# A change to a kernel

A Trainium2 kernel in Tile for eight cores. Each change is traced through the code before it is run; then its result is given, and at the end why.

## The inputs

From the reference program:

~~~python
D_MODEL = 1024
BATCH = 1
SEQ = 512
DEPTH = 1
N_MEM = 256
D_MIX = D_MODEL
D_HGRN = D_MIX // 2
D_POOL = D_MIX - D_HGRN
HGRN_HEADS = 4
HGRN_HEAD_DIM = D_HGRN // HGRN_HEADS
CHUNK = 64
POOL_WINDOWS = (2, 4, 8, 16)
POOL_GROUPS = len(POOL_WINDOWS)
POOL_GROUP_DIM = D_POOL // POOL_GROUPS
D_IN_PROJ = 4 * D_HGRN + D_POOL
D_FF = ((8 * D_MODEL // 3 + 255) // 256) * 256
XA_HEADS = 4
XA_HEAD_DIM = D_MODEL // XA_HEADS
ALPHA = (2.0 * DEPTH) ** 0.25
BETA = (8.0 * DEPTH) ** -0.25
LN_EPS = 1e-5
RMS_EPS = 1e-6
kernel_name = "hymba_hgrn2_pool_macaron_deepnorm"
_drawn_inputs = setup_float32
def setup_float32(seed: int = 0) -> dict:
    key = jax.random.key(0)
    ks = jax.random.split(key, 26)
    L = DEPTH
    nrm = lambda k, shape, scale: jax.random.normal(k, shape, jnp.float32) * scale
    return {
        "x": nrm(ks[0], (BATCH, SEQ, D_MODEL), 1.0),
        "mem": nrm(ks[1], (BATCH, N_MEM, D_MODEL), 1.0),
        "w_ffn1_in": nrm(ks[2], (L, D_MODEL, 2 * D_FF), D_MODEL ** -0.5),
        "w_ffn1_out": nrm(ks[3], (L, D_FF, D_MODEL), BETA * D_FF ** -0.5),
        "ln1_g": 1.0 + nrm(ks[4], (L, D_MODEL), 0.02),
        "ln1_b": nrm(ks[5], (L, D_MODEL), 0.02),
        "w_mix_in": nrm(ks[6], (L, D_MODEL, D_IN_PROJ), D_MODEL ** -0.5),
        "hgrn_lb": nrm(ks[7], (L + 1, D_HGRN), 0.5),
        "hgrn_gnorm": 1.0 + nrm(ks[8], (L, HGRN_HEAD_DIM), 0.02),
        "pool_w": nrm(ks[9], (L, POOL_GROUPS, POOL_GROUP_DIM, POOL_GROUP_DIM), POOL_GROUP_DIM ** -0.5),
        "pool_scale": 1.0 + nrm(ks[10], (L, D_POOL), 0.1),
        "w_mix_out": nrm(ks[11], (L, D_MIX, D_MODEL), BETA * D_MIX ** -0.5),
        "ln2_g": 1.0 + nrm(ks[12], (L, D_MODEL), 0.02),
        "ln2_b": nrm(ks[13], (L, D_MODEL), 0.02),
        "xa_wq": nrm(ks[14], (L, D_MODEL, D_MODEL), D_MODEL ** -0.5),
        "xa_wk": nrm(ks[15], (L, D_MODEL, D_MODEL), D_MODEL ** -0.5),
        "xa_wv": nrm(ks[16], (L, D_MODEL, D_MODEL), BETA * D_MODEL ** -0.5),
        "xa_wo": nrm(ks[17], (L, D_MODEL, D_MODEL), BETA * D_MODEL ** -0.5),
        "ln3_g": 1.0 + nrm(ks[18], (L, D_MODEL), 0.02),
        "ln3_b": nrm(ks[19], (L, D_MODEL), 0.02),
        "w_ffn2_in": nrm(ks[20], (L, D_MODEL, 2 * D_FF), D_MODEL ** -0.5),
        "w_ffn2_out": nrm(ks[21], (L, D_FF, D_MODEL), BETA * D_FF ** -0.5),
        "ln4_g": 1.0 + nrm(ks[22], (L, D_MODEL), 0.02),
        "ln4_b": nrm(ks[23], (L, D_MODEL), 0.02),
    }
def setup_float32(seed=0):
    import zlib
    import numpy as np
    out = dict(_drawn_inputs(seed))
    spreads = {}
    factors = {'ln1_g': 2.789,
     'hgrn_lb': 5.199,
     'hgrn_gnorm': 22.901,
     'ln2_g': 2.862,
     'ln2_b': 2.712,
     'ln3_g': 2.884,
     'ln3_b': 2.806,
     'ln4_g': 7.951,
     'ln4_b': 8.21,
     'pool_scale': 3.48}
    for name, (base, spread) in spreads.items():
        noise = np.random.default_rng([zlib.crc32(name.encode()), seed]).standard_normal(out[name].shape)
        drawn = base * np.exp(spread * noise) if base else spread * noise
        out[name] = __import__('jax').numpy.asarray(drawn.astype(out[name].dtype))
    for name, factor in factors.items():
        out[name] = (out[name] * factor).astype(out[name].dtype)
    return out
def setup_inputs():
    return {k: jnp.asarray(v).astype(jnp.bfloat16) for k, v in setup_float32(0).items()}
~~~

## The kernel

This version passes the check below. Parts that the changes do not touch are left out, as marked.

~~~python
import numpy as np
import ml_dtypes
import concourse.bass as bass
from concourse import mybir
F32 = mybir.dt.float32
BF = mybir.dt.bfloat16
ACT = mybir.ActivationFunctionType
ALU = mybir.AluOpType
AX = mybir.AxisListType
G8 = [list(range(8))]
ALPHA = 2.0 ** 0.25
KT = [(0, 128), (128, 128), (256, 96)]
SMALL = [8, 4, 2, 1]
ROWS = 80
def input_shard_spec():
    c = ("core_a", "core_b", "hbm")
    h = ("core_a", "core_b")
    return {
        "w_ffn1_out": (None, c, None),
        "w_ffn2_out": (None, c, None),
        "hgrn_lb": (None, h),
        "pool_scale": (None, h),
        "pool_w": (None, h, None, None),
        "xa_wk": (None, None, h),
        "xa_wv": (None, None, h),
    }
def _level(n, m):
    s = np.arange(n)[:, None]
    t = np.arange(n)[None, :]
    tb = t % (2 * m)
    base = t - tb
    ref = base + m - 1
    fwd = (tb >= m) & (s > ref) & (s <= t)
    bwd = (tb < m) & (s > t) & (s <= ref)
    return (fwd | bwd).astype(np.float32)
def bc(ap, dim, n):
    shape = list(ap.shape)
    shape[dim] = n
    return ap.broadcast_to(shape)
# ... lines 40 to 63 left out
        def band(tile, off):
            tt = np.arange(128)[None, :] + 128 * tile
            ss = np.arange(128)[:, None] + 128 * (tile + off)
            b = ((tt - ss >= 0) & (tt - ss < w) & (ss >= 0)) / np.minimum(tt + 1, w)
            if off == 0:
                b = b - (tt == ss)
            return b.astype(np.float32)
# ... lines 71 to 75 left out
def kernel(tc, ins, outs):
# ... lines 77 to 80 left out
    NCONST = const_np.shape[1]
    ET = mybir.EngineType
# ... lines 83 to 87 left out
    ):
        def bank(shape=(128, 512), dt=F32):
            return ps.tile(list(shape), dt, tag="bank", name="bank")
        def mm(out, l, r, start, stop):
            return nc.tensor.matmul(out, l, r, start=start, stop=stop)
        def hold(later, earlier):
            tc.add_manual_dep(later.ins, earlier.ins.name,
                              mybir.DependencyInfo(mybir.DependencyClass.Sync, mybir.DependencyReason.DATA),
                              reason="keep the queue free for the exchanges")
        wz = sb.tile([128, 512], BF, name="wz")
# ... lines 98 to 101 left out
        scratch = ps1.tile([128, 512], F32, name="scratch")
        def warm(cols):
            while cols > 0:
                n = min(cols, 512)
                mm(scratch[:, 0:n], wz[:, 0:128], wz[:, 0:n], True, True)
                cols -= n
        load = nc.sync.dma_start
        const = sb.tile([128, NCONST], BF, name="const")
        nc.gpsimd.dma_start(out=const[:, 0:128], in_=const_d[:, 0:128])
        xbuf = sb.tile([128, 8, 1024], BF, name="xbuf", tag="xbuf")
        x_sb = [xbuf[:, t, :] for t in range(4)]
        xT = xbuf[:, 4:8, :].rearrange("p a b -> p (a b)").rearrange("p (k t) -> p k t", k=8)
        def load_x(t):
            load(out=x_sb[t], in_=ins["x"][0, 128 * t : 128 * t + 128, :])
        W = {}
        def alloc_w(i):
            W[i] = (sb.tile([128, 8, 352], BF, name=f"wg{i}", tag="wg"), sb.tile([128, 8, 352], BF, name=f"wu{i}", tag="wu"),
                    sb.tile([128, 3, 1024], BF, name=f"wo{i}", tag="wo"))
        alloc_w(1)
        def load_gu(i, k, n):
            wv = ins[f"w_ffn{i}_in"][0].rearrange("(k p) c -> p k c", p=128)
            return [load(out=W[i][q][:, k : k + n, :], in_=wv[:, k : k + n, bass.ds(pid_s * 352 + 2816 * q, 352)])
                    for q in range(2)]
        def load_wo(i):
            wo = ins[f"w_ffn{i}_out"]
            return [load(out=W[i][2][:, 0:2, :], in_=wo[0, 0:256, :].rearrange("(k p) c -> p k c", p=128)),
                    load(out=W[i][2][0:96, 2, :], in_=wo[0, 256:352, :])]
        load_x(0)
# ... lines 130 to 139 left out
        vec = sb.tile([ROWS, 128], BF, name="vec")
        for n, name in enumerate(["ln1_g", "ln1_b", "ln2_g", "ln2_b", "ln3_g", "ln3_b", "ln4_g", "ln4_b"]):
            nc.gpsimd.dma_start(out=vec[8 * n : 8 * n + 8, :], in_=ins[name][0].rearrange("(a b) -> a b", b=128))
        nc.gpsimd.dma_start(out=vec[66:67, :], in_=ins["hgrn_gnorm"][:, :])
        nc.gpsimd.dma_start(out=vec[67:68, :], in_=ins["pool_scale"][:, :])
        nc.gpsimd.dma_start(out=vec[64:66, :], in_=ins["hgrn_lb"][:, :])
        lbb = sb.tile([128, 2, 128], BF, name="lbb")
        for j in range(2):
            nc.gpsimd.dma_start(out=lbb[:, j, :], in_=bc(ins["hgrn_lb"][j : j + 1, :], 0, 128))
        wmix = sb.tile([128, 8, 8, 128], BF, name="wmix", tag="wmix")
        mv = ins["w_mix_in"][0].rearrange("(k p) c -> p k c", p=128)
        def load_mix(n):
            b = [1, 2, 4, 0, 3][n]
            return load(out=wmix[:, :, n, :], in_=mv[:, :, bass.ds((pid_s // 2) * 128 + b * 512, 128)])
        wk = sb.tile([128, 8, 256], BF, name="wk")
        wv_ = sb.tile([128, 8, 256], BF, name="wv")
        def load_xa(w, n):
            return load(out=w[:], in_=ins[n][0].rearrange("(k p) c -> p k c", p=128))
        mem_sb = sb.tile([128, 1024], BF, name="mem_sb")
        per = sb.tile([128, 640], BF, name="per")
        poolw = sb.tile([128, 128], BF, name="poolw")
        wmo = sb.tile([128, 2, 1024], BF, name="wmo")
        def cst(i, n=1):
            return const[:, i * 128 : (i + n) * 128]
        ident, ones, mean_m, hmean_m, prefix, suffix = (cst(i) for i in range(6))
        masks = const[:, 13 * 128 : 13 * 128 + 160]
        blk = const[:, 13 * 128 + 160 : 13 * 128 + 288]
        rows_m = const[:, 13 * 128 + 288 : 13 * 128 + 416]
        eps5 = sb.tile([128, 2], F32, name="eps5")
        nc.gpsimd.memset(eps5[:, 0:1], 1e-5)
        nc.gpsimd.memset(eps5[:, 1:2], 1e-6)
        nc.scalar.preload_act_table_set("silu_and_others")
        def transpose_x(ts):
            for k in (0, 4):
                for t in ts:
                    pt = bank((128, 4, 128), BF)
                    for i in range(4):
                        nc.tensor.transpose(pt[:, i, :], x_sb[t][:, (k + i) * 128 : (k + i + 1) * 128], ident)
                    copy = nc.vector.tensor_copy if t % 2 == 0 else nc.scalar.copy
                    copy(xT[:, k : k + 4, t * 128 : (t + 1) * 128], pt[:])
        cols = sb.tile([128, ROWS], F32, name="cols")
        FW = {(1, 0): 32, (1, 1): 32, (2, 0): 16, (2, 1): 16, (4, 0): 32, (4, 1): 16, (4, 2): 16}
        MB = {key_: 4 for key_ in FW}
        zrecv = {}
        for key_, w in MB.items():
            F = FW[key_]
            dims = [128, 8, F, w] if key_[0] == 4 else [128, 8, w, F]
            zrecv[key_] = [sb.tile(dims, BF, name=f"zr{key_[0]}_{key_[1]}_{j}") for j in range(8 // w)]
        hg1 = sb.tile([128, 2, 8, 256], BF, name="hg1")
        hg3 = [sb.tile([128, 8, 128], BF, name=f"hg3_{j}") for j in range(4)]
        kv = sb.tile([128, 8, 512], BF, name="kv")
        og = [sb.tile([4 * FW[(4, j)], 8, 256], BF, name=f"og{j}") for j in range(3)]
        shared = [t[:] for z in zrecv.values() for t in z] + [hg1[:]] + [t[:] for t in hg3] + [kv[:]]
        shared += [t[:] for t in og]
        NS = sum(len(z) for z in zrecv.values()) + 4 + 1 + 4 + 3
        with tc.collective(replica_groups=G8, shared_outs=shared, sems=NS) as cc:
            sem = iter(cc.sems)
            def exchange(dst, src, **kw):
                s = next(sem)
                inc = cc.remote_dma_broadcast_einops(dst, src, remote_sem=s, **kw)
                cc.wait_inc(s, inc, acquire=[dst])
            def scatter(key_, j, cuts):
                w = MB[key_]
                F = FW[key_]
                x_first = key_[0] == 4
                snd = sb.tile([128, 8, w, F], BF, name=f"zs{key_[0]}_{key_[1]}_{j}", tag=f"zs{w}_{F}_{j}" + ("b" if key_ == (2, 1) else ""))
                r = None
                snd = snd[:]
                if x_first:
                    snd = snd.rearrange("p s w f -> p s (w f)").rearrange("p s (f w) -> p s f w", w=w)
                for src, m0 in cuts:
                    m = src.shape[1]
                    dst = snd[:, :, :, m0 : m0 + m] if x_first else snd[:, :, m0 : m0 + m, :]
                    if x_first:
                        dst = (dst.rearrange("p s (a u) m -> p m s a u", a=2) if F == 32 else
                               dst.rearrange("p s u m -> p m s u"))
                    elif len(src.shape) == 5:
                        dst = dst.rearrange("p s m (a u) -> p m s a u", a=2)
                    else:
                        dst = dst.rearrange("p s m u -> p m s u")
                    if j == 0 if key_ == (4, 2) else m0 % 2 if m == 1 else m0 == 2 and key_[0] == 2:
                        r = nc.vector.tensor_copy(dst, src)
                    else:
                        r = nc.scalar.copy(dst, src)
                exchange(zrecv[key_][j][:], snd, rearrange="R p S m f -> S p R m f")
                return r
            def newton(y, v, t):
                I32 = mybir.dt.int32
                nc.vector.tensor_scalar(out=t.bitcast(I32), in0=v.bitcast(I32), scalar1=1, scalar2=None,
                                        op0=ALU.logical_shift_right)
                nc.vector.tensor_scalar(out=y.bitcast(I32), in0=t.bitcast(I32), scalar1=-1.0,
                                        scalar2=float(0x5F3759DF), op0=ALU.mult, op1=ALU.add)
                for _ in range(2):
                    nc.vector.tensor_tensor(t, y, y, ALU.mult)
                    nc.vector.scalar_tensor_tensor(out=t, in0=t, scalar=-0.5, in1=v, op0=ALU.mult, op1=ALU.mult)
                    nc.vector.scalar_tensor_tensor(out=y, in0=t, scalar=1.5, in1=y, op0=ALU.add, op1=ALU.mult)
            def reduce_ln(n, c, resid, scale, ah=None, on_act=True):
                pair = n == 2
                F = 32 if pair else FW[(n, c)]
                zr, w = zrecv[(n, c)], MB[(n, c)]
                zz = sb.tile([128, 8, 2, F], BF, name=f"zz{n}{c}", tag=f"zz{c}")
                for j in range(8 // w):
                    acc = bank((128, w, F))
                    ms = slice(w * j, w * j + w)
                    for hf in range(2 if pair else 1):
                        rs = list(range(hf, 8, 2)) if pair else list(range(8))
                        dst = acc[:, :, 16 * hf : 16 * hf + 16] if pair else acc[:]
                        for i, r in enumerate(rs):
                            mm(dst, ident, zr[j][:, r, :, :], i == 0, i == len(rs) - 1)
                    zo, ai, ri = zz[:, ms, 0, :], acc[:], resid[:, ms]
                    if len(resid.shape) == 4:
                        zo, ai = (t.rearrange("p k (a u) -> p k a u", a=2) for t in (zo, ai))
                    nc.vector.scalar_tensor_tensor(out=zo, in0=ai, scalar=scale, in1=ri, op0=ALU.mult, op1=ALU.add)
                    nc.scalar.square(zz[:, ms, 1, :], zz[:, ms, 0, :])
                    if j < 8 // w - 1:
                        yield
                yield
                s4 = sb.tile([128, 4, F], F32, name=f"s4_{n}{c}", tag=f"s4{c}")
                zc = sb.tile([128, 8, F], F32, name=f"zc{n}{c}", tag=f"zc{c}")
                hn = hn2[:, :, 32 * c : 32 * c + 32] if pair else sb.tile([128, 8, F], BF, name=f"hn{n}{c}", tag=f"hn{c}")
                g = bc(cols[:, 16 * (n - 1) : 16 * (n - 1) + 8].unsqueeze(2), 2, F)
                b = bc(cols[:, 16 * (n - 1) + 8 : 16 * n].unsqueeze(2), 2, F)
                if pair:
                    cs = slice(32 * c, 32 * c + 32)
                    sm = bank((128, F))
                    for k in range(8):
                        mm(sm[:], mean_m, zz[:, k, 0, :], k == 0, k == 7)
                    nc.vector.tensor_tensor(zc[:], zz[:, :, 0, :], bc(sm[:].unsqueeze(1), 1, 8), ALU.subtract)
                    nc.vector.tensor_tensor(zg2[:, :, cs], zc[:], g, ALU.mult)
                    nc.scalar.square(s4[:, 0, :], sm[:])
                    yield
                    sm = bank((128, F))
                    for k in range(8):
                        mm(sm[:], mean_m, zz[:, k, 1, :], k == 0, k == 7)
                    yield
                    nc.vector.tensor_tensor(s4[:, 1, :], sm[:], s4[:, 0, :], ALU.subtract)
                    nc.vector.tensor_scalar(out=s4[:, 1, :], in0=s4[:, 1, :], scalar1=0.0, scalar2=None, op0=ALU.max)
                    nc.scalar.activation(s4[:, 2, :], s4[:, 1, :], ACT.Ln, bias=eps5[:, 0:1])
                    nc.scalar.activation(y2[:, cs], s4[:, 2, :], ACT.Exp, scale=-0.5)
                    yield
                    nc.gpsimd.tensor_tensor(zc[:], zc[:], g, ALU.mult)
                    nc.gpsimd.tensor_tensor(zc[:], zc[:], bc(y2[:, cs].unsqueeze(1), 1, 8), ALU.mult)
                    nc.gpsimd.tensor_tensor(hn, zc[:], b, ALU.add)
                    yield
                    return
                sm = bank((128, F))
                st = bank((128, 2, F))
                for k in range(8):
                    mm(sm[:], mean_m, zz[:, k, 0, :], k == 0, k == 7)
                for k in range(8):
                    mm(st[:].rearrange("p a u -> p (a u)"), mean_m, zz[:, k].rearrange("p a u -> p (a u)"),
                       k == 0, k == 7)
                nc.scalar.square(s4[:, 0, :], st[:, 0, :])
                nc.vector.tensor_tensor(zc[:], zz[:, :, 0, :], bc(sm[:].unsqueeze(1), 1, 8), ALU.subtract)
                nc.vector.tensor_tensor(s4[:, 1, :], st[:, 1, :], s4[:, 0, :], ALU.subtract)
                y = s4[:, 2, :]
                if on_act:
                    nc.vector.tensor_scalar(out=s4[:, 1, :], in0=s4[:, 1, :], scalar1=0.0, scalar2=None, op0=ALU.max)
                    nc.scalar.activation(y, s4[:, 1, :], ACT.Ln, bias=eps5[:, 0:1])
                    nc.scalar.activation(y, y, ACT.Exp, scale=-0.5)
                else:
                    nc.vector.tensor_scalar(out=s4[:, 1, :], in0=s4[:, 1, :], scalar1=0.0, scalar2=1e-5,
                                            op0=ALU.max, op1=ALU.add)
                    newton(y, s4[:, 1, :], s4[:, 3, :])
                nc.vector.tensor_tensor(zc[:], zc[:], g, ALU.mult)
                if pair:
                    yield
                yield
                np_ = 2 if n == 1 else 1
                for p in range(np_):
                    kw = 8 // np_
                    sl = slice(kw * p, kw * p + kw)
                    nc.vector.tensor_tensor(zc[:, sl, :], zc[:, sl, :], bc(y.unsqueeze(1), 1, kw), ALU.mult)
                    nc.vector.tensor_tensor(hn[:, sl, :], zc[:, sl, :], b[:, sl, :], ALU.add)
                    if n == 1:
                        dst = hg1[:, c, sl, :].rearrange("p k (j r u) -> p (k j) r u", j=2, u=16)
                        src = hn[:, sl, :].rearrange("p k (j u) -> p (k j) u", j=2)
                        exchange(dst, src, repeat="R p q u -> S p q R u")
                yield
                if n == 1:
                    nc.vector.tensor_scalar(out=ah, in0=hn[:], scalar1=ALPHA, scalar2=None, op0=ALU.mult)
            acts, hns = {}, {}
            hn2 = sb.tile([128, 8, 64], BF, name="hn2")
            y2 = sb.tile([128, 64], F32, name="y2")
            def gate(n, c, i, m, g, u, t=slice(None)):
                a, sg = acts[(n, c)]
                r = nc.scalar.activation(sg[0:m, i, t], g, ACT.Silu)
                nc.vector.tensor_tensor(a[0:m, i, t], sg[0:m, i, t], u, ALU.mult)
                return r
            def alloc_act(n, c):
                N = 8 * FW[(n, c)]
                acts[(n, c)] = (sb.tile([128, 3, N], BF, name=f"act{n}{c}", tag=f"act{c}"),
                                sb.tile([128, 3, N], BF, name=f"sg{n}{c}", tag=f"sg{c}"))
            def gate_up_k(n, c, mov):
                wg, wu, _ = W[min(n, 2)]
                alloc_act(n, c)
                pg = [bank((128, 256)) for _ in KT]
                pu = [bank((128, 256)) for _ in KT]
                for k in range(8):
                    for i, (c0, m) in enumerate(KT):
                        mm(pg[i][0:m, :], wg[:, k, c0 : c0 + m], mov(k), k == 0, k == 7)
                        mm(pu[i][0:m, :], wu[:, k, c0 : c0 + m], mov(k), k == 0, k == 7)
                for i, (c0, m) in enumerate(KT):
                    gate(n, c, i, m, pg[i][0:m, :], pu[i][0:m, :])
            def gate_up_i(n, c, i, mov, t=None):
                if i == 0 and not t:
                    alloc_act(n, c)
                c0, m = KT[i]
                N = 8 * FW[(n, c)] if t is None else 128
                p = bank((128, 2, N))
                for q, w in enumerate(W[min(n, 2)][0:2]):
                    for k in range(8):
                        r = mov(k)
                        o = p[0:m, q, :]
                        if len(r.shape) == 3:
                            o = o.rearrange("p (r x) -> p r x", r=8)
                        mm(o, w[:, k, c0 : c0 + m], r, k == 0, k == 7)
                return gate(n, c, i, m, p[0:m, 0, :], p[0:m, 1, :],
                            slice(None) if t is None else slice(128 * t, 128 * t + 128))
            def down(n, c, hooks={}):
                wo = W[min(n, 2)][2]
                a = acts[(n, c)][0]
                w = MB[(n, c)]
                r = None
                F = FW[(n, c)]
                for j in range(8 // w):
                    cuts = []
                    mts = range(w * j, w * j + w) if n == 1 else range(j, 8, 2)
                    if F == 16:
                        pos = [bank((128, 1, 128)) for _ in mts]
                        for ks in ((0, 1), (2,)):
                            for q, mt in enumerate(mts):
                                for i in ks:
                                    m = KT[i][1]
                                    mm(pos[q][:, 0, :], wo[0:m, i, mt * 128 : (mt + 1) * 128], a[0:m, i, :], i == 0, i == 2)
                        cuts = [(po[:].rearrange("p m (s x) -> p m s x", s=8), q) for q, po in enumerate(pos)]
                    else:
                        for q, mt in enumerate(mts):
                            if q % 2 == 0:
                                po = bank((128, 2, 256))
                            for i, (c0, m) in enumerate(KT):
                                mm(po[:, q % 2, :], wo[0:m, i, mt * 128 : (mt + 1) * 128], a[0:m, i, :], i == 0, i == 2)
                            if q % 2:
                                o = po[:]
                                cuts.append((o.rearrange("p m (j s u) -> p m s j u", j=2, u=16), q - 1))
                            if mt in hooks:
                                hooks[mt]()
                    r = scatter((n, c), j, cuts)
                    if F == 16 and j in hooks:
                        hooks[j]()
                return r
            def out_proj(n, c, w, act):
                for j in range(2):
                    cuts = []
                    for m0 in (0, 2):
                        po = bank((128, 2, 128))
                        for q in range(2):
                            mt = 4 * j + m0 + q
                            for i in range(2):
                                mm(po[:, q, :], w[:, i, mt * 128 : (mt + 1) * 128], act[i], i == 0, i == 1)
                        cuts.append((po[:].rearrange("p m (s u) -> p m s u", u=16), m0))
                    r = scatter((n, c), j, cuts)
                return r
            def xmov(hf):
                return lambda k: xT[:, k, 256 * hf : 256 * hf + 256]
            load(out=mem_sb[:], in_=ins["mem"][0, bass.ds((pid_s % 2) * 128, 128), :])
            load_xa(wk, "xa_wk")
            load_mix(0)
            load_mix(1)
            EX = sb.tile([128, 4, 8, 128], BF, name="E")
            E, QL = EX[:, 0:2], EX[:, 2:4, 0:7]
            KL = sb.tile([128, 2, 8, 128], BF, name="KL")
            nc.vector.memset(QL[:, :, 0:3, :], 0.0)
            nc.vector.memset(KL[:, :, 0:3, :], 0.0)
            warm(2560)
            transpose_x((0, 1))
            gate_up_k(1, 0, xmov(0))
# ... lines 417 to 425 left out
            memT = sb.tile([128, 8, 128], BF, name="memT")
# ... lines 427 to 432 left out
            h0 = sb.tile([128, 8, 2, 32], BF, name="h0")
            for hf in range(2):
                nc.vector.tensor_scalar(
# ... lines 436 to 438 left out
                    scalar1=ALPHA, scalar2=None, op0=ALU.mult)
            pv = bank((128, ROWS), BF)
            nc.tensor.transpose(pv[:, 0:68], vec[0:68, :], ident[0:68, 0:68])
            nc.vector.tensor_copy(cols[:, 0:68], pv[:, 0:68])
            ah1 = sb.tile([128, 8, 2, 2, 16], BF, name="ah1")
            ah2 = sb.tile([128, 8, 64], BF, name="ah2")
            lbt = sb.tile([128, 3, 128], F32, name="lbt")
# ... lines 446 to 449 left out
            def own(k, t0=0, nt=256):
                return hg1[:, bass.ds(th, 1), k, t0 : t0 + nt].rearrange("p h t -> p (h t)")
            def prev(k, t0=0, nt=256):
                return hg1[:, 0, k, t0 : t0 + nt]
            e = sb.tile([128, 4, 128], F32, name="e", tag="e")
            l2 = sb.tile([128, 4, 128], F32, name="l2", tag="l2")
            la = sb.tile([128, 4, 128], F32, name="la", tag="la")
            kk = sb.tile([128, 4, 128], F32, name="kk", tag="kk")
            lf = sb.tile([128, 4, 128], BF, name="lf")
            key = sb.tile([128, 4, 128], BF, name="key")
            iv = sb.tile([128, 4, 256], BF, name="iv")
            def forget_mm(p):
                src = own if p else prev
                pf = bank((128, 2, 128))
                for t in range(2):
                    for k in range(8):
                        mm(pf[:, t, :], src(k, 128 * t, 128), wmix[:, k, 0, :], k == 0, k == 7)
                return pf
            def forget_log(p, pf):
                sl = slice(2 * p, 2 * p + 2)
                first = nc.scalar.activation(e[:, sl, :], pf[:], ACT.Exp, scale=-1.0)
                nc.vector.tensor_scalar(out=e[:, sl, :], in0=e[:, sl, :], scalar1=1e18, scalar2=None, op0=ALU.min)
                nc.scalar.activation(l2[:, sl, :], e[:, sl, :], ACT.Ln, bias=1.0)
                nc.vector.tensor_tensor(la[:, sl, :], e[:, sl, :], lb2, ALU.mult)
                nc.scalar.activation(la[:, sl, :], la[:, sl, :], ACT.Ln, bias=1.0)
                nc.vector.tensor_tensor(kk[:, sl, :], e[:, sl, :], olb2, ALU.mult)
                nc.vector.tensor_tensor(lf[:, sl, :], la[:, sl, :], l2[:, sl, :], ALU.subtract)
                return first
            def forget_key(p):
                sl = slice(2 * p, 2 * p + 2)
                nc.scalar.activation(l2[:, sl, :], l2[:, sl, :], ACT.Exp, scale=-1.0)
                nc.vector.tensor_tensor(key[:, sl, :], kk[:, sl, :], l2[:, sl, :], ALU.mult)
            def values_mm(p):
                src = own if p else prev
                piv = bank((128, 2, 256))
                for t in range(2):
                    for k in range(8):
                        mm(piv[:, t, :], src(k, 128 * t, 128), wmix[:, k, 1:3, :].rearrange("p n c -> p (n c)"),
                           k == 0, k == 7)
                return piv
            S0 = sb.tile([128, 128], BF, name="S0")
# ... lines 491 to 500 left out
            kvs = sb.tile([128, 512], BF, name="kvs")
# ... lines 502 to 523 left out
            flag = sb.tile([128, 1], F32, name="flag")
# ... lines 525 to 530 left out
            wq = sb.tile([128, 8, 1024], BF, name="wq", tag="xbuf")
            for k in range(0, 8, 2):
                load(out=wq[:, k : k + 2, :], in_=ins["xa_wq"][0, 128 * k : 128 * k + 256, :].rearrange("(k p) c -> p k c", p=128))
            qg = sb.tile([128, 2, 256], F32, name="qg", tag="qg")
            sqg = sb.tile([128, 2, 256], BF, name="sqg")
            pqg = [bank((128, 256)) for _ in range(2)]
            def qg_mm(n):
                for k in range(8):
                    mm(pqg[n][:], wmix[:, k, 3 + n, :], own(k), k == 0, k == 7)
                nc.scalar.activation(qg[:, n], pqg[n][:], ACT.Exp, scale=-1.0)
            def cap(n):
                nc.vector.tensor_scalar(out=qg[:, n], in0=qg[:, n], scalar1=1e18, scalar2=None, op0=ALU.min)
            def sig(n):
                nc.scalar.activation(qg[:, n], qg[:, n], ACT.Ln, bias=1.0)
                nc.scalar.activation(qg[:, n], qg[:, n], ACT.Exp, scale=-1.0)
            def gated(n):
                nc.vector.tensor_tensor(sqg[:, n], pqg[n][:], qg[:, n], ALU.mult)
            qs = sqg[:, 0, :]
            def exponents(j):
                pa, pb = bank((128, 4, 128)), bank((128, 4, 128))
                mm(pa[:].rearrange("p a b -> p (a b)"), lf[:, 2 + j, :], cst(6, 4), True, True)
                mm(pb[:, 0:3, :].rearrange("p a b -> p (a b)"), lf[:, 2 + j, :], cst(10, 3), True, True)
                mm(pb[:, 3, :], lf[:, 2 + j, :], suffix if j == 0 else prefix, True, True)
                nc.scalar.activation(E[:, j, 0:4, :], pa[:], ACT.Exp)
                nc.scalar.activation(E[:, j, 4:8, :], pb[:], ACT.Exp)
            def own_values(t):
                piv = bank((128, 256))
                for k in range(8):
                    mm(piv[:], own(k, 128 * t, 128), wmix[:, k, 1:3, :].rearrange("p n c -> p (n c)"), k == 0, k == 7)
                nc.scalar.copy(iv[:, 2 + t, :], piv[:])
# ... lines 561 to 570 left out
            esf = sb.tile([128, 2, 128], BF, name="esf")
            ksf = sb.tile([128, 2, 128], BF, name="ksf")
# ... lines 573 to 576 left out
            kkm = sb.tile([128, 2, 128], BF, name="kkm")
# ... lines 578 to 586 left out
            Ep = sb.tile([128, 256], BF, name="Ep")
# ... lines 588 to 602 left out
            ST = [sb.tile([128, 128], BF, name=f"ST{j}") for j in range(3)]
            q128 = sb.tile([128, 128], BF, name="q128")
            k128 = sb.tile([128, 128], BF, name="k128")
            qp = sb.tile([128, 256], BF, name="qp")
            osq = sb.tile([128, 256], BF, name="osq")
            o1 = sb.tile([128, 256], F32, name="o1")
            rr = sb.tile([128, 256], F32, name="rr")
            om = sb.tile([128, 256], BF, name="om")
            Sm = sb.tile([128, 2, 5, 32], BF, name="Sm")
            Sd = sb.tile([128, 2, 32], BF, name="Sd")
            Sx = sb.tile([128, 2, 128], BF, name="Sx")
            pl = sb.tile([128, 256], BF, name="pl")
            pm = sb.tile([128, 256], BF, name="pm")
# ... lines 616 to 632 left out
            def mix_out(j):
                js = slice(128 * j, 128 * j + 128)
                po[j] = bank((128, 128))
                mm(po[j][:], S0[:], qp[:, js], True, False)
                if j == 1:
                    mm(po[1][:], iv[:, 2, 0:128], ST[2][:], False, False)
                mm(po[j][:], iv[:, 2 + j, 0:128], ST[j][:], False, True)
                nc.scalar.square(osq[:, js], po[j][:])
            def norm():
                pms = bank((128, 256))
                for j in range(2):
                    js = slice(128 * j, 128 * j + 128)
                    mm(pms[:, js], hmean_m, osq[:, js], True, True)
                nc.scalar.activation(rr[:], pms[:], ACT.Ln, bias=eps5[:, 1:2])
                nc.scalar.activation(rr[:], rr[:], ACT.Exp, scale=-0.5)
            def out_rows():
                for j in range(2):
                    js = slice(128 * j, 128 * j + 128)
                    nc.vector.scalar_tensor_tensor(out=o1[:, js], in0=po[j][:], scalar=cols[:, 66:67], in1=sqg[:, 1, js],
                                                   op0=ALU.mult, op1=ALU.mult)
                for j in range(2):
                    js = slice(128 * j, 128 * j + 128)
                    nc.vector.tensor_tensor(om[:, js], o1[:, js], rr[:, js], ALU.mult)
# ... lines 656 to 698 left out
            b16 = sb.tile([128, 8], BF, name="b16")
            bq = sb.tile([128, 8], F32, name="bq")
# ... lines 701 to 704 left out
            def q_bias(i, ks):
                for m in range(8):
                    for k in ks:
                        mm(pbq[:, i, m : m + 1], wq[:, k, m * 128 : (m + 1) * 128], b16[:, k : k + 1], k == ks[0], k == ks[-1])
# ... lines 709 to 716 left out
            wxo = sb.tile([128, 8, 1024], BF, name="wxo", tag="wmix")
# ... lines 718 to 726 left out
            zg2 = sb.tile([128, 8, 64], BF, name="zg2", tag="kk")
            qT = sb.tile([128, 8, 64], BF, name="qT")
            qf = sb.tile([128, 8, 64], F32, name="qf", tag="e")
            pq = [bank((128, 4, 64)) for _ in range(2)]
            def q_proj(c, h):
                cs = slice(32 * c, 32 * c + 32)
                for m in range(4):
                    for k in range(8):
                        mm(pq[h][:, m, cs], wq[:, k, (4 * h + m) * 128 : (4 * h + m + 1) * 128], zg2[:, k, cs], k == 0, k == 7)
            for c in (0, 0, 0, 0, 1, 1):
                next(g[c])
# ... lines 738 to 745 left out
            next(g[1])
            nc.gpsimd.tensor_scalar(out=ah2[:], in0=hn2[:], scalar1=ALPHA, scalar2=None, op0=ALU.mult)
            for h in range(2):
                hs = slice(4 * h, 4 * h + 4)
                nc.vector.scalar_tensor_tensor(out=qf[:, hs], in0=pq[h][:], scalar=1.0 / 16, in1=bc(y2[:].unsqueeze(1), 1, 4), op0=ALU.mult, op1=ALU.mult)
                nc.vector.tensor_tensor(qT[:, hs], qf[:, hs], bc(bq[:, hs].unsqueeze(2), 2, 64), ALU.add)
            warm(700)
            pss = [bank((128, 256)) for _ in range(2)]
            pe = sb.tile([128, 2, 256], F32, name="pe", tag="qg")
            pb_ = sb.tile([128, 2, 256], BF, name="pb_")
            mx = sb.tile([128, 2, 2], F32, name="mx")
            ppt = [bank((128, 2, 128), BF) for _ in range(2)]
            pT = sb.tile([128, 2, 2, 128], BF, name="pT")
# ... lines 759 to 764 left out
            for a in range(2):
                nc.vector.tensor_reduce(mx[:, a, 0:1], pss[a][:], axis=AX.X, op=ALU.max, negate=True)
                nc.scalar.activation(pe[:, a], pss[a][:], ACT.Exp, bias=mx[:, a, 0:1], accum_out=mx[:, a, 1:2])
            for a in range(2):
                nc.vector.reciprocal(mx[:, a, 1:2], mx[:, a, 1:2])
                nc.vector.tensor_scalar(out=pb_[:, a], in0=pe[:, a], scalar1=mx[:, a, 1:2], scalar2=None, op0=ALU.mult)
            for a in range(2):
                warm(1200 if a == 0 else 300)
                for t in range(2):
                    nc.tensor.transpose(ppt[a][:, t, :], pb_[:, a, 128 * t : 128 * t + 128], ident)
                nc.vector.tensor_copy(pT[:, a], ppt[a][:])
            oa = sb.tile([128, 8, 64], BF, name="oa")
            for a in range(2):
                pao = bank((128, 4, 64))
                warm(200)
                for b in range(2):
                    h = 2 * a + b
                    for v in range(2):
                        for t in range(2):
                            mm(pao[:, 2 * b + v, :], kv[:, 2 * h + t, 256 + 128 * v : 384 + 128 * v],
                               pT[:, a, t, 64 * b : 64 * b + 64], t == 0, t == 1)
                nc.scalar.copy(oa[:, 4 * a : 4 * a + 4], pao[:])
            warm(400)
            zz = sb.tile([128, 8, 2, 64], BF, name="zz3")
            for m0, n in ((0, 4), (4, 2), (6, 2)):
                acc = bank((128, n, 64))
                ms = slice(m0, m0 + n)
                for m in range(n):
                    for k in range(8):
                        mm(acc[:, m, :], wxo[:, k, (m0 + m) * 128 : (m0 + m + 1) * 128], oa[:, k, :], k == 0, k == 7)
                nc.vector.tensor_tensor(zz[:, ms, 0, :], acc[:], ah2[:, ms], ALU.add)
                nc.scalar.square(zz[:, ms, 1, :], zz[:, ms, 0, :])
            sm3 = bank((128, 64))
            for k in range(8):
                mm(sm3[:], mean_m, zz[:, k, 0, :], k == 0, k == 7)
            warm(300)
            st = bank((128, 2, 64))
            for k in range(8):
                mm(st[:].rearrange("p a u -> p (a u)"), mean_m, zz[:, k].rearrange("p a u -> p (a u)"), k == 0, k == 7)
            hn3 = [sb.tile([128, 8, 16], BF, name=f"hn3{g}") for g in range(4)]
            zc3 = [sb.tile([128, 8, 32], F32, name=f"zc3{p}", tag=f"zc{p}") for p in range(2)]
            def ln3_centre(p, xs=slice(0, 32)):
                cs = slice(32 * p + xs.start, 32 * p + xs.stop)
                nc.vector.tensor_tensor(zc3[p][:, :, xs], zz[:, :, 0, cs], bc(sm3[:, cs].unsqueeze(1), 1, 8), ALU.subtract)
            def ln3_gain(p, xs=slice(0, 32)):
                nc.vector.tensor_tensor(zc3[p][:, :, xs], zc3[p][:, :, xs],
                                        bc(cols[:, 32:40].unsqueeze(2), 2, xs.stop - xs.start), ALU.mult)
            def ln3_out(g):
                z = zc3[g // 2][:, :, 16 * (g % 2) : 16 * (g % 2) + 16]
                nc.vector.tensor_tensor(z, z, bc(s4[:, 2, 16 * g : 16 * g + 16].unsqueeze(1), 1, 8), ALU.mult)
                zi, bi = (t.rearrange("p (a q) x -> p a q x", q=2) for t in (z, bc(cols[:, 40:48].unsqueeze(2), 2, 16)))
                nc.vector.tensor_tensor(hn3[g][:].rearrange("p (q a) x -> p a q x", q=2), zi, bi, ALU.add)
                exchange(hg3[g][:], hn3[g][:].rearrange("p k x -> p (k x)"), repeat="R p f -> S p R f")
            s4 = sb.tile([128, 3, 64], F32, name="s43")
            nc.scalar.square(s4[:, 0, :], st[:, 0, :])
            lo, hi = slice(0, 16), slice(16, 32)
            ln3_centre(0, lo)
            ln3_gain(0, lo)
            ln3_centre(0, hi)
            nc.vector.tensor_tensor(s4[:, 1, :], st[:, 1, :], s4[:, 0, :], ALU.subtract)
            nc.vector.tensor_scalar(out=s4[:, 1, :], in0=s4[:, 1, :], scalar1=0.0, scalar2=None, op0=ALU.max)
            nc.scalar.activation(s4[:, 2, :], s4[:, 1, :], ACT.Ln, bias=eps5[:, 0:1])
            nc.scalar.activation(s4[:, 2, :], s4[:, 2, :], ACT.Exp, scale=-0.5)
            nc.scalar.preload_act_table_set("silu_and_others")
            ln3_gain(0, hi)
            ln3_out(0)
            ln3_out(1)
            ln3_centre(1)
            ln3_gain(1)
            ln3_out(2)
            ln3_out(3)
            def run(g):
                for _ in g:
                    pass
            def mov2(j):
                v = hg3[j][:].rearrange("p r (k x) -> p r k x", k=8)
                return lambda k: v[:, :, 4 * (k % 2) + k // 2, :]
            AH = 1.1875
            ids = sb.tile([128, 3, 129], BF, name="ids", tag="kk")
            for i, f in enumerate((AH, ALPHA - AH, 0.5)):
                nc.gpsimd.tensor_scalar(out=ids[:, i, 0:128], in0=ident, scalar1=f, scalar2=None, op0=ALU.mult)
                nc.gpsimd.memset(ids[:, i, 128:129], f)
            gB, bB = (sb.tile([128, 256], BF, name=n + "B") for n in ("ln4_g", "ln4_b"))
            for n, t in (("ln4_g", gB), ("ln4_b", bB)):
                load(out=t[:], in_=bc(ins[n][0].rearrange("(a c) -> a c", a=4).unsqueeze(0), 0, 32))
            bm = sb.tile([128, 128], F32, name="bm")
            orows = {}
            hx = [sb.tile([128, 2, FW[(4, j)], 4], BF, name=f"hx{j}") for j in range(3)]
            def ln4(j, on_act=True):
                F = FW[(4, j)]
                P = 4 * F
                zt = sb.tile([128, 514], F32, name=f"zt{j}", tag=["e", "l2", "la"][j])
                t = zt[0:P, 0:256].rearrange("p (q c) -> p q c", q=2)
                zg = t if j == 0 else zt[0:P, 256:512].rearrange("p (q c) -> p q c", q=2)
                z = [zt[0:P, 256 + 129 * q : 385 + 129 * q] for q in range(2)]
                sm, sq = (sb.tile([P, 2], F32, name=f"{n}4{j}") for n in ("sm", "sq"))
                v = sb.tile([P, 3], F32, name=f"v4{j}")
                orow = sb.tile([P, 256], BF, name=f"orow{j}")
                totals = []
                acc = [bank((P, 129)) for _ in range(2)]
                for q in range(2):
                    for i_ in range(2):
                        mm(acc[q][:], hx[j][:, q].rearrange("p x a -> p (x a)"), ids[:, i_, :], i_ == 0, False)
                yield
                for q in range(2):
                    for r in range(8):
                        mm(acc[q][:], zrecv[(4, j)][q][:, r].rearrange("p x a -> p (x a)"), ids[:, 2, :], False, r == 7)
                    if j == 0:
                        nc.vector.tensor_copy(z[q], acc[q][:])
                        total = z[q][:, 128:129]
                    else:
                        nc.vector.tensor_copy(sm[:, q : q + 1], acc[q][:, 128:129])
                        total = sm[:, q : q + 1]
# ... lines 878 to 890 left out
                def centre(q):
                    nc.vector.scalar_tensor_tensor(out=zg[:, q, :], in0=z[q][:, 0:128], scalar=m1,
                                                   in1=gB[0:P, 128 * q : 128 * q + 128], op0=ALU.subtract, op1=ALU.mult)
                centre(0)
                yield
                msq = bank((P, 1))
                for q in range(2):
                    mm(msq[:], bm[0:P, 0:P], sq[:, q : q + 1], q == 0, q == 1)
                nc.vector.tensor_scalar(out=v[:, 1:2], in0=msq[:], scalar1=v[:, 0:1], scalar2=0.0,
                                        op0=ALU.subtract, op1=ALU.max)
                nc.scalar.activation(v[:, 1:2], v[:, 1:2], ACT.Ln, bias=eps5[0:P, 0:1])
                nc.scalar.activation(v[:, 1:2], v[:, 1:2], ACT.Exp, scale=-0.5)
                yield
                centre(1)
                yield
                orows[j] = nc.vector.scalar_tensor_tensor(out=orow[:], in0=zg.rearrange("p q c -> p (q c)"), scalar=v[:, 1:2], in1=bB[0:P], op0=ALU.mult, op1=ALU.add)
                exchange(og[j][:], orow[:], repeat="R p f -> S p R f")
            def write(j):
                d = None
                for h, r0 in enumerate([(0, 256), (128,), (384,)][j]):
                    d = nc.sync.dma_start(
                        out=outs[0][0, r0 : r0 + 128, :].rearrange("(r u) (a c) -> (u a) r c", u=16, a=4),
                        in_=og[j][64 * h : 64 * h + 64])
                    if h:
                        hold(d, orows[2])
                return d
            for g in range(4):
                o = hx[max(g - 1, 0)][:, :, 16 * (g == 1) : 16 * (g == 1) + 16, :]
                nc.vector.tensor_copy(o.rearrange("p q x a -> p q a x"), hn3[g][:].rearrange("p (q a) x -> p q a x", q=2))
            warm(7000)
            for g in range(2):
                for i in range(3):
                    gate_up_i(4, 0, i, mov2(g), g)
            gate_up_i(4, 1, 0, mov2(2))
            down(4, 0)
            nc.vector.tensor_copy(bm[:], rows_m)
            gate_up_i(4, 1, 1, mov2(2))
            gate_up_i(4, 1, 2, mov2(2))
            ln = [ln4(j) for j in range(3)]
            gate_up_i(4, 2, 0, mov2(3))
            down(4, 1)
            next(ln[0])
            next(ln[0])
            next(ln[0])
            gate_up_i(4, 2, 1, mov2(3))
            next(ln[0])
            next(ln[0])
            gate_up_i(4, 2, 2, mov2(3))
            nc.scalar.preload_act_table_set("natural_log_exp_and_others")
            next(ln[0])
            down(4, 2, {0: lambda: next(ln[0])})
# ... lines 942 to 950 left out
~~~

## The check

Each version is built for the chip and then run in the instruction-level simulator with its race detector on. The run must end, and the outputs must be finite and agree with the reference within bounds. A version can fail by a data race, a semaphore race, a deadlock, NaN or inf, wrong values, a read of memory that it has not written, or a refusal by the build. The simulator fills memory that was never written with NaN and refuses most reads of bytes that still belong to an earlier tile. Tile gives a tile its slot at its first write; tiles of one tag take their slots in the order in which the code first writes them, while other ready work may be reordered; a deadlock over slots is found when the kernel is built.

## Change 1, to the kernel above

~~~diff
--- before.py
+++ after.py
@@ -191,7 +191,7 @@
         og = [sb.tile([4 * FW[(4, j)], 8, 256], BF, name=f"og{j}") for j in range(3)]
         shared = [t[:] for z in zrecv.values() for t in z] + [hg1[:]] + [t[:] for t in hg3] + [kv[:]]
         shared += [t[:] for t in og]
-        NS = sum(len(z) for z in zrecv.values()) + 4 + 1 + 4 + 3
+        NS = sum(len(z) for z in zrecv.values()) + 4 + 1 + 5 + 3
         with tc.collective(replica_groups=G8, shared_outs=shared, sems=NS) as cc:
             sem = iter(cc.sems)
             def exchange(dst, src, **kw):
@@ -354,6 +354,16 @@
                         if len(r.shape) == 3:
                             o = o.rearrange("p (r x) -> p r x", r=8)
                         mm(o, w[:, k, c0 : c0 + m], r, k == 0, k == 7)
+                if n == 4:
+                    a, sg = acts[(n, c)]
+                    ts = slice(128 * t, 128 * t + 128) if t is not None else slice(None)
+                    x = c + 1 if t is None else t
+                    pv = p[0:m].rearrange("p q (r x) -> p q r x", r=8)
+                    for q in range(2):
+                        nc.vector.tensor_tensor(pv[:, q], pv[:, q], yr[0:m, :, 16 * x : 16 * x + 16], ALU.mult)
+                    nc.scalar.activation(sg[0:m, i, ts], p[0:m, 0, :], ACT.Silu, bias=bgu[0:m, 0, i : i + 1])
+                    return nc.vector.scalar_tensor_tensor(out=a[0:m, i, ts], in0=p[0:m, 1, :], scalar=bgu[0:m, 1, i : i + 1],
+                                                          in1=sg[0:m, i, ts], op0=ALU.add, op1=ALU.mult)
                 return gate(n, c, i, m, p[0:m, 0, :], p[0:m, 1, :],
                             slice(None) if t is None else slice(128 * t, 128 * t + 128))
             def down(n, c, hooks={}):
@@ -798,41 +808,42 @@
             for k in range(8):
                 mm(sm3[:], mean_m, zz[:, k, 0, :], k == 0, k == 7)
             warm(300)
-            st = bank((128, 2, 64))
-            for k in range(8):
-                mm(st[:].rearrange("p a u -> p (a u)"), mean_m, zz[:, k].rearrange("p a u -> p (a u)"), k == 0, k == 7)
             hn3 = [sb.tile([128, 8, 16], BF, name=f"hn3{g}") for g in range(4)]
             zc3 = [sb.tile([128, 8, 32], F32, name=f"zc3{p}", tag=f"zc{p}") for p in range(2)]
-            def ln3_centre(p, xs=slice(0, 32)):
-                cs = slice(32 * p + xs.start, 32 * p + xs.stop)
-                nc.vector.tensor_tensor(zc3[p][:, :, xs], zz[:, :, 0, cs], bc(sm3[:, cs].unsqueeze(1), 1, 8), ALU.subtract)
-            def ln3_gain(p, xs=slice(0, 32)):
-                nc.vector.tensor_tensor(zc3[p][:, :, xs], zc3[p][:, :, xs],
-                                        bc(cols[:, 32:40].unsqueeze(2), 2, xs.stop - xs.start), ALU.mult)
-            def ln3_out(g):
+            s4 = sb.tile([128, 3, 64], F32, name="s43")
+            yb = zrecv[(1, 0)][0][:].rearrange("p r m f -> p (r m f)")[:, 0:1024]
+            yr = yb.bitcast(F32).rearrange("p (r x) -> p r x", r=8)
+            def ln3_rows(g):
+                x = slice(16 * g, 16 * g + 16)
                 z = zc3[g // 2][:, :, 16 * (g % 2) : 16 * (g % 2) + 16]
-                nc.vector.tensor_tensor(z, z, bc(s4[:, 2, 16 * g : 16 * g + 16].unsqueeze(1), 1, 8), ALU.mult)
-                zi, bi = (t.rearrange("p (a q) x -> p a q x", q=2) for t in (z, bc(cols[:, 40:48].unsqueeze(2), 2, 16)))
-                nc.vector.tensor_tensor(hn3[g][:].rearrange("p (q a) x -> p a q x", q=2), zi, bi, ALU.add)
+                nc.vector.tensor_tensor(z, zz[:, :, 0, x], bc(sm3[:, x].unsqueeze(1), 1, 8), ALU.subtract)
+                zi, gi = (t.rearrange("p (a q) x -> p a q x", q=2) for t in (z, bc(cols[:, 32:40].unsqueeze(2), 2, 16)))
+                nc.vector.tensor_tensor(hn3[g][:].rearrange("p (q a) x -> p a q x", q=2), zi, gi, ALU.mult)
                 exchange(hg3[g][:], hn3[g][:].rearrange("p k x -> p (k x)"), repeat="R p f -> S p R f")
-            s4 = sb.tile([128, 3, 64], F32, name="s43")
-            nc.scalar.square(s4[:, 0, :], st[:, 0, :])
-            lo, hi = slice(0, 16), slice(16, 32)
-            ln3_centre(0, lo)
-            ln3_gain(0, lo)
-            ln3_centre(0, hi)
-            nc.vector.tensor_tensor(s4[:, 1, :], st[:, 1, :], s4[:, 0, :], ALU.subtract)
+            nc.scalar.square(s4[:, 0, :], sm3[:])
+            ln3_rows(0)
+            ln3_rows(1)
+            sq3 = bank((128, 64))
+            for k in range(8):
+                mm(sq3[:], mean_m, zz[:, k, 1, :], k == 0, k == 7)
+            nc.vector.tensor_tensor(s4[:, 1, :], sq3[:], s4[:, 0, :], ALU.subtract)
             nc.vector.tensor_scalar(out=s4[:, 1, :], in0=s4[:, 1, :], scalar1=0.0, scalar2=None, op0=ALU.max)
             nc.scalar.activation(s4[:, 2, :], s4[:, 1, :], ACT.Ln, bias=eps5[:, 0:1])
             nc.scalar.activation(s4[:, 2, :], s4[:, 2, :], ACT.Exp, scale=-0.5)
             nc.scalar.preload_act_table_set("silu_and_others")
-            ln3_gain(0, hi)
-            ln3_out(0)
-            ln3_out(1)
-            ln3_centre(1)
-            ln3_gain(1)
-            ln3_out(2)
-            ln3_out(3)
+            exchange(yr, s4[:, 2, :], repeat="R p f -> S p R f")
+            ln3_rows(2)
+            ln3_rows(3)
+            b3 = sb.tile([128, 8], BF, name="b3")
+            nc.vector.tensor_copy(b3[:], cols[:, 40:48])
+            bgu = sb.tile([128, 2, 3], F32, name="bgu")
+            pb3 = bank((128, 2, 3))
+            for q, w in enumerate(W[2][0:2]):
+                for i, (c0, m) in enumerate(KT):
+                    for k in range(8):
+                        mm(pb3[0:m, q, i : i + 1], w[:, k, c0 : c0 + m], b3[:, k : k + 1], k == 0, k == 7)
+            for i, (c0, m) in enumerate(KT):
+                nc.vector.tensor_copy(bgu[0:m, :, i], pb3[0:m, :, i])
             def run(g):
                 for _ in g:
                     pass
@@ -914,10 +925,16 @@
                     if h:
                         hold(d, orows[2])
                 return d
-            for g in range(4):
-                o = hx[max(g - 1, 0)][:, :, 16 * (g == 1) : 16 * (g == 1) + 16, :]
-                nc.vector.tensor_copy(o.rearrange("p q x a -> p q a x"), hn3[g][:].rearrange("p (q a) x -> p q a x", q=2))
-            warm(7000)
+            for p in range(2):
+                nc.gpsimd.tensor_tensor(zc3[p][:], zc3[p][:], bc(cols[:, 32:40].unsqueeze(2), 2, 32), ALU.mult)
+                nc.gpsimd.tensor_tensor(zc3[p][:], zc3[p][:], bc(s4[:, 2, 32 * p : 32 * p + 32].unsqueeze(1), 1, 8), ALU.mult)
+                for g in (2 * p, 2 * p + 1):
+                    o = hx[max(g - 1, 0)][:, :, 16 * (g == 1) : 16 * (g == 1) + 16, :]
+                    z, b = (t.rearrange("p (a q) x -> p q a x", q=2) for t in (
+                        zc3[p][:, :, 16 * (g % 2) : 16 * (g % 2) + 16], bc(cols[:, 40:48].unsqueeze(2), 2, 16)))
+                    for q in range(2):
+                        nc.gpsimd.tensor_tensor(o[:, q].rearrange("p x a -> p a x"), z[:, q], b[:, q], ALU.add)
+            warm(1500)
             for g in range(2):
                 for i in range(3):
                     gate_up_i(4, 0, i, mov2(g), g)
~~~

### Trace

1. The diff, hunk by hunk.
 - `NS`: the hg3 term goes from 4 to 5, so one more remote semaphore.
 - `gate_up_i`: a new branch for `n == 4`. It touches the PSUM tile `p`, `yr`, `bgu`, `sg` and `a`.
 - Layer norm 3: `st` is removed and `sq3` added. `ln3_rows` sends `hn3` without the 1/std factor and without the bias. `yr`, a float32 view of `zrecv[(1, 0)][0]`, is the target of a new exchange. `b3`, `bgu` and the bank `pb3` are new.
 - `hx`: built on Pool from `zc3`, `s4` and `cols` rather than copied from `hn3`.
 - `warm(7000)` becomes `warm(1500)`.

2. Semaphore count. `exchange` runs 7·2 = 14 times from the scatters (MB is 4 for each key, so 8//4 = 2), 4 times for hg1 (two chunks, two pieces), once for kv, 4 times for hg3, once for `yr` and 3 times for og: 27. NS = 14 + 4 + 1 + 5 + 3 = 27. Each exchange has its own semaphore from `next(sem)`, taken in the same order on all cores, so no wait can be met by another exchange's increment.

3. Shape of `yr`. FW[(1,0)] = 32 and w = 4 give dims [128, 8, 4, 32] in BF: 1024 elements, 2048 bytes per partition. As float32 that is 512 = 8·64, so `yr` is [128, 8, 64]. The source `s4[:, 2, :]` is [128, 64] float32. The pattern "R p f -> S p R f" is the one hg3 uses, and row R receives 256 bytes. Sender and receiver dtypes agree, so no cast is asked for.

4. Can a peer's write into `yr` meet a core still reading the old contents? The old readers are `mm(dst, ident, zr[j][:, r, :, :], ...)` in `reduce_ln(1, 0)`. Take core B as reader and core A as writer.
 - B's reads feed `zz`, then `hn`, then B's exchange into `hg1[:, 0, ...]`.
 - A's `wait_inc` with `acquire=[dst]` precedes A's reads of hg1: `prev` reads half 0 on each core.
 - A's mixer result goes through scatter (2, ·), `reduce_ln(2, ·)`, `zg2`, `qT`, the scores, `oa`, `zz`, and `s4[:, 2, :]`, the source of A's new send.

 The intermediate mixer lines are partly left out, but the mixer output needs keys and values over the earlier tokens, and `out_proj` sends it to all peers. Each link is a data dependency with a completion wait, so B's reads finish before A's write. The first exchange's own writes into those bytes were acquired before B's reads.

5. Local order on `yr`. The acquire covers `yr`, which names the same tile as `zrecv[(1, 0)][0]`. The new reads `yr[0:m, :, 16 * x : 16 * x + 16]` come after it in code, so they depend on the acquire. No printed line puts anything else in those bytes. The row is filled for all 8 r and all 64 columns: x = 0, 1 for (4,0), then 2 for (4,1) and 3 for (4,2), ending at column 64.

6. Is t = 0 mistaken for None? `ts` and `x` both test `is None` or `is not None`. With t = 0: ts = 0:128, x = 0. With t = 1: ts = 128:256, x = 1, and `alloc_act` is skipped because `not t` is false. With c = 1, t None: N = 128, x = 2. `pv` is [m, 2, 8, 16], `pv[:, q]` is [m, 8, 16], and the `yr` slice is [m, 8, 16].

7. Algebra. With h = g·(z − mean), W^T(h·y + b) = y·(W^T h) + W^T b. y depends on the token only, and `mean_m` makes it equal on all partitions, so multiplying output rows of any partition is right. The gate is Silu(p0 + bias) and the result is (p1 + bias)·sg: op0 add, op1 mult with `in1=sg`. The column order (r x) of `p` matches `mov2`, which yields [p, r, x], so row r meets `yr[:, r]`.

8. Order of k. `hn3` is stored as "(q a)" with k = 2a + q, and `mov2` reads 4·(k%2) + k//2. k = 5 gives q = 1, a = 2, position 6, and 4 + 2 = 6. The write in `ln3_rows` keeps that layout.

9. Legality of the new operands. The vector multiply has one PSUM input and one SBUF input and writes float32 to PSUM; the last operation likewise reads PSUM `p` and SBUF `sg`. The Trainium skill's PSUM page limits VectorE to one PSUM tensor input and to 4-byte writes, and both are met. Pool touches `zc3`, `cols`, `s4` and `hx` only, all in SBUF. Bias columns are float32 [m, 1].

10. PSUM collisions: could ScalarE read `p` while VectorE works in that bank? Silu needs the multiplied half 0, and the final vector operation needs `sg`. The second multiply (q = 1) and Silu share a bank without sharing bytes, but dependencies between two engines are kept per bank. `sm3`, read by `nc.scalar.square` and by `ln3_rows`, is covered alike.

11. `pb3`. Six groups of eight matmuls run one after another, each starting at k == 0. A start clears the bits of the whole bank but leaves data, as the PSUM page says, and each earlier group is already complete, so finished columns stand. For i = 2, m = 96, and only rows 0:96 are copied into `bgu` and read. The operand W[2] is used by `gate_up_i(4, 0, ...)` with no load of it printed between, and lines left out inside that span lie within `ln4` only; its loads come earlier. `b3` holds values that were BF inputs, so the cast is exact.

12. Variance. `sq3` averages the squares in `zz[:, k, 1, :]`, and `s4[:, 0, :]` is the square of `sm3`, the same mean `st` held. The max and Ln with `eps5` remain, so no negative or NaN appears. The Silu table preload follows the Exp.

13. `hx` on Pool. For each p, `zc3[p]` holds z − mean after `ln3_rows(2p)` and `ln3_rows(2p+1)`; it is multiplied by g, then by y, and b is added. `o[:, q]` viewed as "p a x" is [128, 4, 16], and `z[:, q]` from "p (a q) x" is [128, 4, 16] with k = 2a + q, the old layout. g = 0, 1 fill the two halves of `hx[0]`; g = 2, 3 fill `hx[1]` and `hx[2]`. Does Pool overwrite `zc3` before VectorE has read it? The `hn3` multiply is a tracked reader and comes first in code. Consecutive Pool steps keep each partition on its own core.

14. Slots and deadlock. `sq3` and `pb3` are read by vector work that needs no later matmul. The gate banks wait for `yr`, whose senders wait on nothing from FFN 2, so there is no cycle. SBUF growth is `b3` (16 bytes) and `bgu` (24 bytes) plus padding. `warm` writes only `scratch`.

15. Weighing. No step leaves a fault. The riskiest access is the remote write into the reused `zrecv[(1, 0)][0]`; it is closed by the chain from `exchange(dst, src, repeat="R p q u -> S p q R u")` of `hn` through to `s4[:, 2, :]`. What remains is a size-changing `bitcast` on a shared tile and a second acquire of it, which no printed line refuses. The forecast is a pass.

Verdict before the run: it passes the check (chance of passing: 80 in 100).

### Result

The version passed the check.

## Why change 1 passed

A near version produced NaN or inf:

~~~text
concourse.bass_interp.WorkerFailure: Worker process crashed during simulation: 2 (exit code 1), 3 (exit code 1), 7 (exit code 1)
Worker 2 raised bass_rust.NonfiniteError: s43_1487 has 128 nan elements, 0.78125%
(The other workers' errors are in this exception's `raised`, and on stderr.)
~~~

From that version to this one:

~~~diff
--- before.py
+++ after.py
@@ -832,5 +832,5 @@
             nc.scalar.activation(s4[:, 2, :], s4[:, 2, :], ACT.Exp, scale=-0.5)
             nc.scalar.preload_act_table_set("silu_and_others")
-            exchange(yb.rearrange("p (r f) -> p r f", r=8), s4[:, 2, :].bitcast(BF), repeat="R p f -> S p R f")
+            exchange(yr, s4[:, 2, :], repeat="R p f -> S p R f")
             ln3_rows(2)
             ln3_rows(3)
~~~

The change holds because the 1/std rows cross the cores as the float32 values they are. `s4[:, 2, :]` is [128, 64] float32, and `yr` views the 1024 BF elements of `zrecv[(1, 0)][0]` as 512 = 8·64 float32. So `exchange(yr, s4[:, 2, :], repeat="R p f -> S p R f")` reads finite numbers.

The near version differs in that line alone: it read `s4[:, 2, :].bitcast(BF)`, 128 BF elements per partition, 16384 in all. The message gives 128 NaN elements as 0.78125%, and 128/16384 is exactly that. A float32's low 16 bits are arbitrary mantissa bits; read as BF they can have an all-ones exponent. One such column, alike in all 128 partitions, is the likely source. The deciding rule comes from the message: the simulator tests a source in the dtype by which it is accessed. Near source and destination were both BF, so equal dtypes alone did not protect it. A byte-preserving copy of those bits would probably be harmless on a chip; not run.

The other risk, a peer's push into reused bytes, is closed by data: the old reads feed `hn`, its hg1 exchange, the mixer, the scatters and at last `s4`. `wait_inc` itself holds no engine; its `acquire=[dst]` makes the later `yr` reads wait.

The trace in hindsight. The forecast was right. Step 3 decided the dtype point with "Sender and receiver dtypes agree", but the near version's also agreed (BF and BF); what counts is that the elements sent are finite in the accessed dtype, and the trace did not state that. The recount of 27 semaphores holds, with the kv exchange taken from left-out lines. Step 4's mixer chain, step 7's reading of `mean_m` and step 11's loads of W[2] also rest on left-out lines. The result settles step 15's doubt for the build and the simulator: the size-changing bitcast of the shared tile and its second acquire were accepted.

To carry over. When an exchange is moved into a reused buffer of another dtype, check that the view sent has the data's own dtype: float32 bits read as BF can be NaN to the simulator though both ends agree.
